# A change to a kernel

A Trainium2 kernel in Tile. Each change is traced through the code before it is run; then its result is given, and at the end why.

## The inputs

From the reference program:

~~~python
D_MODEL = 1024
BATCH = 1
SEQ = 2048
DEPTH = 1
DEC_BATCH = 8
DEC_SEQ = 8
PAST_LEN = 16384
PAGE_SIZE = 128
MIX_WIDTH = D_MODEL
RET_HEADS = 4
RET_DK = (MIX_WIDTH // 2) // RET_HEADS
RET_DV = RET_DK
RET_W = RET_HEADS * RET_DK
HG_HEADS = 4
HG_DK = (MIX_WIDTH - RET_W) // HG_HEADS
HG_DV = HG_DK
HG_W = HG_HEADS * HG_DK
IN_COLS = 4 * RET_W + 4 * HG_W
D_FF = 4 * D_MODEL
CHUNK = 64
ROPE_BASE = 10000.0
NORM_EPS = 1e-6
kernel_name = "retnet_hgrn2_parallel_heads_step"
_drawn_inputs = setup_inputs
def setup_inputs(seed: int = 0) -> dict:
    key = jax.random.key(seed)
    ks = jax.random.split(key, 16)
    f32 = jnp.float32
    nrm = lambda k, shape, s: jax.random.normal(k, shape, f32) * s
    return {
        "x_prompt": nrm(ks[0], (BATCH, SEQ, D_MODEL), 1.0),
        "x_sample": nrm(ks[1], (DEC_BATCH, DEC_SEQ, D_MODEL), 1.0),
        "state_ret": nrm(ks[2], (DEPTH, DEC_BATCH, RET_HEADS, RET_DK, RET_DV), 0.3),
        "state_hgrn": nrm(ks[3], (DEPTH, DEC_BATCH, HG_HEADS, HG_DK, HG_DV), 0.3),
        "norm_mix_w": 1.0 + nrm(ks[4], (DEPTH, D_MODEL), 0.02),
        "w_in": nrm(ks[5], (DEPTH, D_MODEL, IN_COLS), D_MODEL ** -0.5),
        "ret_norm_w": 1.0 + nrm(ks[6], (DEPTH, RET_DV), 0.02),
        "hgrn_norm_w": 1.0 + nrm(ks[7], (DEPTH, HG_DV), 0.02),
        "lb_logits": nrm(ks[8], (DEPTH + 1, HG_W), 0.5),
        "w_out": nrm(ks[9], (DEPTH, MIX_WIDTH, D_MODEL), MIX_WIDTH ** -0.5),
        "norm_ffn_w": 1.0 + nrm(ks[10], (DEPTH, D_MODEL), 0.02),
        "w_up": nrm(ks[11], (DEPTH, D_MODEL, D_FF), D_MODEL ** -0.5),
        "w_down": nrm(ks[12], (DEPTH, D_FF, D_MODEL), D_FF ** -0.5),
        "final_norm_w": 1.0 + nrm(ks[13], (D_MODEL,), 0.02),
    }
def setup_inputs(seed=0):
    import zlib
    import numpy as np
    out = dict(_drawn_inputs(seed))
    spreads = {}
    factors = {'ret_norm_w': 6.779, 'hgrn_norm_w': 6.822, 'norm_ffn_w': 3.486, 'final_norm_w': 2.737}
    for name, (base, spread) in spreads.items():
        noise = np.random.default_rng([zlib.crc32(name.encode()), seed]).standard_normal(out[name].shape)
        drawn = base * np.exp(spread * noise) if base else spread * noise
        out[name] = __import__('jax').numpy.asarray(drawn.astype(out[name].dtype))
    for name, factor in factors.items():
        out[name] = (out[name] * factor).astype(out[name].dtype)
    return out
~~~

## The kernel

This version passes the check below. Parts that the changes do not touch are left out, as marked.

~~~python
import heapq
from collections import deque
from contextlib import ExitStack
import numpy as np
import concourse.bass as bass
from concourse import mybir
F32 = mybir.dt.float32
F32R = mybir.dt.float32r
U8 = mybir.dt.uint8
AF = mybir.ActivationFunctionType
ALU = mybir.AluOpType
P = 128
D = 1024
KB = D // P
SEQ = 2048
NSEQ = 8
SLEN = 8
NS = NSEQ * SLEN
PAST = 16384
H = 4
DK = 128
FF = 4096
# ... lines 23 to 34 stand in the diff
NLV = len(LEVELS) + 2
GAM = [1.0 - 2.0 ** (-5.0 - h) for h in range(H)]
GROUPS = ((0, 0, 512), (0, 512, 512), (0, 1024, 512), (NS, 1536, 512))
NT = NS + SEQ
NFG = 3
WT = 1024
HALF = WT // 2
NQ = FF // (4 * P)
NO = NQ // 2
PAIRS = ((5, 4), (0, 1), (7, 3))
NBP = len(PAIRS) * H
W_BP = 0
W_V = W_BP + 2 * NBP
W_O = W_V + 2 * H
W_UQ0 = W_O + 8
# ... lines 50 to 56 stand in the diff
PLACE = PLACE_OF = {name: q for q, name in QUARTER.items()}
A_PLACE = {"A11": 0, "A12": 1, "A21": 2, "A22": 3}
PRODUCTS = (("A11", "B11"), ("S2", "T2"), ("A12", "B21"), ("S3", "T3"), ("S1", "T1"), ("A22", "T4"), ("S4", "B22"))
OCTET = (("A11", "B11", True, ("U",)), ("A12", "B21", False, ((0, 0),)), ("S1", "T1", True, ((1, 1),)),
         ("S4", "B22", False, ((0, 1),)), ("S3", "T3", True, ((1, 1),)), ("A22", "T4", False, ((1, 0),)),
         ("S2", "T2", True, ("U",)))
LAST_OCTET = (("A11", "B11", True, ("U", (0, 0))), ("S2", "T2", True, ("U",)), ("S1", "T1", True, ((1, 1),)),
              ("S4", "B22", False, ((0, 1),)), ("S3", "T3", True, ((1, 1),)), ("A22", "T4", False, ((1, 0),)),
              ("A12", "B21", True, ((0, 0),)))
STEPS = ((("B11",), ("B11",)), (("B21",), ("B21",)), (("B12",), ("+T1", "T1")), (("B22",), ("B22", "+T3")),
         ((), ("T3", "+T2")), ((), ("+T4", "T4")), ((), ("T2",)))
LAST_STEPS = ((("B11", "B12"), ("B11", "+T1")), (("B22",), ("+T3", "+T2", "T2")), ((), ("T1",)), ((), ("B22",)),
              (("B21",), ("T3",)), ((), ("+T4", "T4")), ((), ("B21",)))
N_ORDER = (0, 1, 4, 5, 2, 3, 6, 7)
C_ID = 0
C_RM = C_ID + P
C_RS = C_RM + H * P
C_GQ = C_RS + H * P
C_GS = C_GQ + H * P
C_KS = C_GS + H * NS
C_KSS = C_KS + H
C_SM = C_KSS + H
NCONST = C_SM + 4
V_MIX, V_FFN, V_FIN, V_RN, V_HN, V_LB = 0, 8, 16, 24, 25, 26
NVEC = V_LB + 2 * H
def in_groups(sample, prompt):
    out = []
    for ns, p0, n in GROUPS:
        out += [sample[:ns], prompt[p0:p0 + n]]
    return np.concatenate(out, 0)
def constants():
    c = np.zeros((P, NCONST), np.float64)
    c[:, C_ID:C_ID + P] = np.eye(P)
    s = np.arange(P)[:, None]
    t = np.arange(P)[None, :]
    sc = DK ** -0.5
    same = (s // SLEN == t // SLEN) & (s < NS) & (t < NS)
# ... lines 94 to 120 left out
def lay_out_weights(w_in, w_out, w_up, w_down):
# ... lines 122 to 135 left out
    for ps in ((0, 1), (2, 3)):
        bl = [wo[kind, p, :, n] for n in N_ORDER for p in ps for kind in (1, 0)]
# ... lines 138 to 153 left out
    return w
class _Lazy:
    def __init__(self, table, key):
        self.table, self.key = table, key
    def __getitem__(self, i):
        return self.table[self.key][i]
class Kernel:
    def __init__(self, tc, I, O):
        self.tc, self.nc, self.I, self.O = tc, tc.nc, I, O
        self.agenda, self.n_at, self.now = [], 0, 0
    def at(self, when, fn, *a):
        heapq.heappush(self.agenda, (when, self.n_at, fn, a))
        self.n_at += 1
    def later(self, ticks, fn, *a):
        self.at(self.now + ticks, fn, *a)
    def tick(self):
        self.now += 1
        while self.agenda and self.agenda[0][0] <= self.now:
            _, _, fn, a = heapq.heappop(self.agenda)
            fn(*a)
    def flush(self):
        while self.agenda:
            when, _, fn, a = heapq.heappop(self.agenda)
            self.now = max(self.now, when)
            fn(*a)
    def get(self, dt=F32):
        return self.sl.tile([P, self.slab], dt, tag=self.tags[0], name="slab")
    def fetch(self, dst, src):
        i = self.nc.sync.dma_start(dst, src)
        if self.ordered:
            self.tc.keep_in_program_order(i)
    def load(self):
        return self.ld.tile([P, self.slab], F32, tag=self.tags[1], name="ld")
    def getr(self):
        return self.get(F32R)
# ... lines 189 to 196 stand in the diff
                self.plan_pair(kind, 3 * p + 1)
                if p in (0, H - 1):
                    self.plan_pair(kind, 3 * p + 2)
                self.units += [(kind, W_V + 2 * p + j) for j in range(2)]
            self.units += [(kind, W_O + j) for j in range(4 if i else 8)]
        self.n_first = len(self.units)
        self.sums = {}
        for g in range(NFG):
            self.units += [("kept", W_O + 4 + j) for j in range(4)]
            self.units += [("w", W_UQ0 + i) for i in range(4)]
            for t in range(1, NQ):
                self.units += [("x", W_UQ0 + 4 * t, name) for name, _ in PRODUCTS]
            for o in range(NO):
                for name, *_ in LAST_OCTET if o == NO - 1 else OCTET:
                    self.units += [("x", W_DQ0 + 4 * (2 * o + v), name) for v in range(2)]
    def plan_pair(self, kind, bp):
        self.units += [(kind, W_BP + 2 * bp + m) for m in range(2)]
    def raw_tile(self):
# ... lines 215 to 221 stand in the diff
        elif e[0] == "w":
            self.raws[j] = self.feed_raw()
            self.nc.sync.dma_start(self.raws[j], self.I["w"][e[1]])
        elif e[0] == "x":
            self.raws[j] = self.feed_raw()
            src = self.I["w"][e[1] + A_PLACE[e[2]]] if e[2][0] == "A" else self.sums[e[1:]]
            self.nc.sync.dma_start(self.raws[j], src)
    def plan_sums(self, sets, when, pace):
        nc, x = self.nc, {}
        def load(base):
            for name in ("A21", "A22", "A11", "A12"):
                x[name] = self.raw_tile()
                nc.sync.dma_start(x[name], self.I["w"][base + A_PLACE[name]])
        def total(base, name, into, a, op, b):
            nc.vector.tensor_tensor(out=x[into], in0=x[a], in1=x[b], op=op)
            kept = self.sums[base, name] = self.dp.tile([P, WT], F32, name=f"s{base}{name}")
            nc.sync.dma_start(kept, x[into])
        for k, base in enumerate(sets):
            t = when + pace * k
            self.later(t, load, base)
            for j, todo in enumerate((("S1", "A22", "A21", ALU.add, "A22"), ("S3", "A21", "A11", ALU.subtract, "A21"),
                                      ("S2", "A11", "A22", ALU.subtract, "A11"), ("S4", "A12", "A12", ALU.subtract, "A11"))):
                self.later(t + 40 + 6 * j, total, base, *todo)
    def feed_raw(self):
        return self.rp.tile([P, WT], F32, tag="fraw", name="raw", bufs=NFRAW)
    def unit(self, i):
        n, room = len(self.units), 6
        j = i
        while j < n and j <= i + self.ahead:
            room -= 2
            if room < 0 and j > i:
                break
            if j >= self.w_next:
                lead = 4 if j < self.n_first else 7
                while self.w_load < n and self.w_load <= j + lead and (self.feeding or self.w_load < self.n_first + 4):
# ... lines 257 to 263 left out
    def w_tile(self):
        return self.wp.tile([P, WT], F32R, tag="w", name="w", bufs=6)
    def full_unit(self, j, raw, ticks):
        hi, lo = self.wts[j] = self.w_tile(), self.w_tile()
        if j == 0:
            for cut in (slice(0, HALF), slice(HALF, WT)):
# ... lines 270 to 275 left out
    def issue(self, j):
        nc, e = self.nc, self.units[j]
        if e[0] == "kept":
            self.wts[j] = self.w_tile(), self.w_tile()
            for part, kept in zip(self.wts[j], self.kept[e[1]]):
                nc.sync.dma_start(part.bitcast(F32), kept)
        else:
            self.full_unit(j, self.raws.pop(j), 0 if j < 4 else 4)
    def later_part(self, j, ticks):
        if ticks:
            self.later(ticks, self.second_part, j)
# ... lines 287 to 292 left out
    def next_unit(self):
# ... lines 294 to 297 left out
        if e[0] == "keep":
            self.kept[e[1]] = [self.dp.tile([P, WT], F32, name=f"w{e[1]}{part}") for part in ("hi", "lo")]
            for part, kept in zip(r, self.kept[e[1]]):
                self.nc.sync.dma_start(kept, part.bitcast(F32))
# ... lines 302 to 304 left out
    def take(self, n):
        out = []
        for _ in range(n):
            if not self.blocks:
                hi, lo = self.next_unit()
                self.blocks.extend((hi[:, k * P:(k + 1) * P], lo[:, k * P:(k + 1) * P]) for k in range(WT // P))
            out.append(self.blocks.popleft())
        return out
    def proj(self, g, blocks, acts):
        if self.singles:
            out = [(self.bank()[:, :c1 - c0], c0, c1) for c0, c1 in g.pieces]
        else:
            pj = self.bank2()
            out = [(pj[:, i, :c1 - c0], c0, c1) for i, (c0, c1) in enumerate(g.pieces)]
        n = len(blocks)
        for j, ((wh, wl), (ah, al)) in enumerate(zip(blocks, acts)):
            for q, (w, a) in enumerate(((wh, ah), (wh, al), (wl, ah))):
                for ps, c0, c1 in out:
                    self.matmul(ps, w, a[:, c0:c1], start=j == 0 and q == 0, stop=j == n - 1 and q == 2)
        return out
    def cut(self, src, hi, lo, T, lag=0):
        self.nc.scalar.copy(hi[:, :T], src[:, :T])
        second = lambda: self.nc.vector.tensor_tensor(out=lo[:, :T], in0=src[:, :T], in1=hi.bitcast(F32)[:, :T], op=ALU.subtract)
        self.later(lag, second) if lag else second()
    def rsqrt(self, out, src, scratch, eps, n=1):
        self.nc.scalar.activation(scratch, src, AF.Ln, bias=eps, scale=1.0 / n)
        self.nc.scalar.activation(out, scratch, AF.Exp, scale=-0.5)
    def sigmoids(self, *todo):
        with self.soon():
            for out, src in todo:
                self.nc.scalar.activation(out, src, AF.Sigmoid)
            self.tc.keep_in_program_order(self.nc.scalar.preload_act_table_set("natural_log_exp_and_others"))
    def mm(self, cols=512):
        return self.pm.tile([P, 512], F32, tag="mm", name="mm")[:, :cols]
    def build(self):
        nc, tc, I = self.nc, self.tc, self.I
# ... lines 341 to 346 stand in the diff
            self.feeding = False
            self.ordered = True
            self.ahead = 2
            self.wts, self.second, self.kept = {}, {}, {}
            self.blocks = deque()
            self.mix_end = [0, 0]
            self.plan_stream()
            self.vec = cp.tile([P, NVEC], F32, name="vec")
            self.ones = cp.tile([P, P], F32, name="ones")
            self.ones_r = cp.tile([P, P], F32R, name="ones_r")
            nc.vector.memset(self.ones, 1.0)
            nc.vector.tensor_copy(self.ones_r, self.ones)
            eps = cp.tile([P, 2], F32, name="eps")
            nc.vector.memset(eps[:, 0:1], EPS)
# ... lines 361 to 378 stand in the diff
            g.pieces = [(0, g.T)] if g.T <= 512 else [(0, g.T // 2), (g.T // 2, g.T)]
            g.segs = [list(range(first)), list(range(first, nch))]
            gs.append(g)
        return gs
    def mixing_pools(self, ctx):
        tc = self.tc
        self.slab, self.tags = SLAB, ("slab", "ld")
        self.mp = ctx.enter_context(tc.tile_pool(name="mp", bufs=1))
        self.sl = ctx.enter_context(tc.tile_pool(name="sl", bufs=NSLAB))
        self.ld = ctx.enter_context(tc.tile_pool(name="ld", bufs=NLD))
        self.singles = True
        self.pj = ctx.enter_context(tc.tile_pool(name="pj", bufs=4, space=bass.MemoryType.PSUM))
        self.pm = ctx.enter_context(tc.tile_pool(name="pm", bufs=4, space=bass.MemoryType.PSUM))
    def feeding_pools(self, ctx):
        tc = self.tc
        self.singles = False
        self.slab, self.tags = FSLAB, ("fslab", "fld")
        self.sl = ctx.enter_context(tc.tile_pool(name="fsl", bufs=NFSLAB, reuse_waits="tile"))
        self.ld = ctx.enter_context(tc.tile_pool(name="fld", bufs=NFLD, reuse_waits="tile"))
        self.rp = ctx.enter_context(tc.tile_pool(name="rp", bufs=NFRAW, reuse_waits="tile"))
        self.feeding = True
        self.pj = ctx.enter_context(tc.tile_pool(name="pf", bufs=4, space=bass.MemoryType.PSUM, reuse_waits="tile"))
    def bank(self):
# ... lines 402 to 408 stand in the diff
        self.ident = con[:, C_ID:C_ID + P]
        nc.scalar.dma_start(self.vec, self.I["vec"])
        nc.scalar.preload_act_table_set("natural_log_exp_and_others")
        self.norm_start(gs[0])
        self.ahead = 5
        self.unit(0)
        self.reset = cp.tile([P, P + NS], F32, name="reset")
        nc.gpsimd.memset(self.reset, 1.0)
        nc.gpsimd.memset(self.reset[:, P:].rearrange("p (c t) -> p c t", t=SLEN)[:, :, 0:1], 0.0)
        self.S = cp.tile([P, 2 * H, P], F32, name="S")
        self.AT = [[cp.tile([P, 3, P], F32, name=f"AT{j}{i}") for i in range(2)] for j in range(2)]
        self.ATs = [cp.tile([P, P], F32, name=f"ATs{j}") for j in range(2)]
        for a in self.AT[0] + self.AT[1] + self.ATs:
            nc.gpsimd.memset(a, 0.0)
# ... lines 423 to 428 stand in the diff
                    self.next_unit()
# ... lines 430 to 447 stand in the diff
            self.out_proj(g)
            self.ffn(g, fs[i + 1] if i + 1 < NFG else None)
    def gather(self, g, dst, tiles):
        for m, to, at in g.sources:
            self.nc.sync.dma_start(dst[:, to], tiles(m)[:, at])
    def masks(self):
        self.fetch(self.msk.rearrange("p m t -> p (m t)"), self.I["msk"])
    def lower_bounds(self, cp):
        nc = self.nc
        l0, l1 = self.vec[:, V_LB:V_LB + H], self.vec[:, V_LB + H:V_LB + 2 * H]
        t = cp.tile([P, 6, H], F32, name="lbt")
        self.lb = cp.tile([P, H], F32, name="lb")
        self.a1 = cp.tile([P, H], F32, name="a1")
        self.na1 = cp.tile([P, H], F32, name="na1")
        mx, e0, e1, sm = t[:, 0], t[:, 1], t[:, 2], t[:, 3]
        nc.vector.tensor_tensor(out=mx, in0=l0, in1=l1, op=ALU.max)
        nc.vector.tensor_tensor(out=t[:, 4], in0=l0, in1=mx, op=ALU.subtract)
        nc.vector.tensor_tensor(out=t[:, 5], in0=l1, in1=mx, op=ALU.subtract)
        nc.scalar.activation(t[:, 1:3], t[:, 4:6], AF.Exp)
        nc.vector.tensor_tensor(out=sm, in0=e0, in1=e1, op=ALU.add)
        nc.vector.reciprocal(sm, sm)
        nc.vector.tensor_tensor(out=self.lb, in0=e0, in1=sm, op=ALU.mult)
        nc.vector.tensor_scalar(out=self.a1, in0=self.lb, scalar1=-1.0, scalar2=1.0, op0=ALU.mult, op1=ALU.add)
        nc.vector.tensor_scalar(out=self.na1, in0=self.a1, scalar1=-1.0, scalar2=None, op0=ALU.mult)
    def x_block(self, g, kb, start=False):
        s = self.get() if start else self.load()
        o = KB * g.off + kb * g.T
        self.fetch(s[:, :g.T], self.I["x"][:, o:o + g.T])
        return s
    def parts(self, src, n):
        t, half = self.getr(), self.slab // 2
        hi, lo = t[:, :n], t[:, half:half + n] if 2 * n <= self.slab else self.getr()[:, :n]
        self.nc.scalar.copy(hi, src)
        self.nc.vector.tensor_tensor(out=lo, in0=src, in1=hi.bitcast(F32), op=ALU.subtract)
        return hi, lo
# ... lines 483 to 487 left out
    def both_sums(self, g, parts):
        out = []
        for (c0, c1), (hi, lo) in zip(g.pieces, parts):
            ps = self.mm(c1 - c0)
            self.column_sums(ps, hi, lo)
            out.append(ps)
        return out
    def add_square(self, g, acc, src, eng=None):
        nc, T = self.nc, g.T
# ... lines 497 to 502 left out
    def starts(self, g):
        g.h = []
        g.starts = ([0] if g.ns else []) + [g.ns + C * c for c in range(g.n // C)]
        g.part, g.od = {}, {}
    def tables(self, g):
        cs = self.I["cs"].rearrange("p (a t) -> p a t", a=2)
        g.cos, g.sin = self.get(), self.get()
        self.fetch(g.cos[:, :g.T], cs[:, 0, g.off:g.off + g.T])
        self.fetch(g.sin[:, :g.T], cs[:, 1, g.off:g.off + g.T])
    def norm_start(self, g):
        nc, T = self.nc, g.T
        self.starts(g)
        g.post, g.x = True, []
        for kb in range(KB):
            x, hi, lo = self.x_block(g, kb, True), self.getr(), self.getr()
# ... lines 518 to 524 left out
            g.h.append((hi, lo))
            g.x.append(x)
        part = [None, None]
        def square(kb):
            part[kb % 2] = self.add_square(g, part[kb % 2], g.x[kb], nc.vector)
        def both():
            g.sq = part[0]
            nc.vector.tensor_tensor(out=g.sq[:, :T], in0=g.sq[:, :T], in1=part[1][:, :T], op=ALU.add)
        def factor():
            g.rs, ln = self.get(), self.get()
            for c0, c1 in g.pieces:
                sl = slice(c0, c1)
# ... lines 537 to 539 left out
        for kb in range(KB):
            self.at(24 + 2 * kb, square, kb)
        self.at(24 + 2 * KB, both)
        self.later(0, self.tables, g)
        self.later(60, factor)
    def norm_rest(self, g):
        t = dict(enumerate(g.x))
        self.plan_apply(g, t, lambda kb: None, 2, 5)
        g.x = None
    def norm_squares(self, g):
        self.starts(g)
        g.post, x = False, {"sum": None}
        def square(kb):
            x["sum"] = self.add_square(g, x["sum"], self.x_block(g, kb), self.nc.vector)
        def split():
            x["parts"] = self.halves(g, x["sum"])
        def factor():
            g.rs, ln = self.get(), self.get()
            for (c0, c1), parts in zip(g.pieces, x["parts"]):
                ps = self.mm(c1 - c0)
                self.column_sums(ps, *parts)
                self.rsqrt(g.rs[:, c0:c1], ps, ln[:, c0:c1], self.eps, D)
        for kb in range(KB):
            self.later(4 + 4 * kb, square, kb)
        self.later(4 * KB + 12, split)
        self.later(4 * KB + 22, factor)
    def norm_apply(self, g):
        t = {}
        def load(kb):
            t[kb] = self.x_block(g, kb, True)
        self.plan_apply(g, t, load, 1, 9)
        self.later(2, self.tables, g)
    def plan_apply(self, g, t, load, start, pace):
        nc, T = self.nc, g.T
        h = g.h_next = {}
        def scale(kb):
            s = t[kb][:, :T]
            nc.vector.scalar_tensor_tensor(out=s, in0=s, scalar=self.vec[:, V_MIX + kb:V_MIX + kb + 1], in1=g.rs[:, :T],
                                           op0=ALU.mult, op1=ALU.mult)
            hi, lo = h[kb] = self.getr(), self.getr()
            nc.scalar.copy(hi[:, :T], s)
        def rest(kb):
            hi, lo = h[kb]
# ... lines 583 to 589 stand in the diff
        nc = self.nc
        if g.ns:
            g.qm = [self.get(), self.get()]
            for q in g.qm:
                nc.gpsimd.memset(q, 0.0)
        g.o, g.oc = {}, {}
        prev = None
        for p in range(H):
            b = {}
            gates = self.gates(g, p - 1, prev) if p > 1 else ()
            if p == H - 1 and nxt is not None:
                self.norm_squares(nxt)
            if p == 0 and not g.post:
                g.h = [g.h_next[kb] for kb in range(KB)]
                self.plan_sums(*SUMS[g.i])
            self.project(g, p, b, gates)
            self.mixer(g, p, b)
            if p == H - 1:
                self.load_heads(g, (0, 1))
            if p in (0, H - 1):
                self.open_gates(g, self.gates(g, p, b))
            if p == 0 and g.post:
                g.post, g.h = False, [g.h_next[kb] for kb in range(KB)]
            if p == H - 1:
                if nxt is not None:
                    self.norm_apply(nxt)
            self.values(g, p, b)
            prev = b
    def block(self, g):
        return self.proj(g, self.take(KB), g.h)
    def normed(self, g, pj):
        z = self.get()
        for ps, c0, c1 in pj:
            with self.soon():
                if g.post:
# ... lines 625 to 628 left out
    def soon(self):
        return self.tc.high_priority(SOON)
# ... lines 631 to 648 left out
    def gated(self, g, todo):
        for b, key, col, z, sg in todo:
            q = b[key] = self.get()
            self.later(3, lambda q=q, z=z, sg=sg, col=col: self.nc.vector.scalar_tensor_tensor(
# ... lines 653 to 656 left out
    def project(self, g, p, b, gates=()):
        nc, T = self.nc, g.T
        start = p == 0 and g.post
        if start:
# ... lines 661 to 664 left out
            self.flush()
# ... lines 666 to 685 left out
        self.later(3, forget)
        self.later(3, lambda: nc.vector.tensor_tensor(out=hq[:, :T], in0=z[:, :T], in1=sgq[:, :T], op=ALU.mult))
        for i, key in enumerate(("rq", "rk")):
# ... lines 689 to 695 left out
            self.later(5, lambda q=q, xs=xs: nc.vector.tensor_tensor(out=q[:, :T], in0=q[:, :T], in1=xs[:, :T], op=ALU.add))
            b[key] = q
    def values(self, g, p, b):
# ... lines 699 to 701 left out
        for i0 in range(0, len(g.starts), 4):
            part = g.starts[i0:i0 + 4]
            pj = [self.bank() for _ in range(0, len(part), 2)]
            vs = [self.get() for _ in range(0, len(part), 2)]
            for i, s in enumerate(part):
                cut = slice(i % 2 * 256, i % 2 * 256 + 256)
                for kb in range(KB):
                    hh, hl = g.h[kb]
                    cols = slice((kb % 4) * 256, (kb % 4 + 1) * 256)
# ... lines 711 to 718 left out
                else:
                    b["vc"].append(pair)
                if i % 2 or i == len(part) - 1:
                    with self.soon():
                        nc.scalar.copy(v[:, :cut.stop], pj[i // 2][:, :cut.stop])
    def sample_states(self, which, h):
        out = []
        src = self.I["ret_s"] if which == 0 else self.I["hg_s"]
        for i in range(2):
            s = self.load()
            self.nc.sync.dma_start(s[:, :512].rearrange("p (s v) -> p s v", v=P),
                                   src[4 * i:4 * i + 4, h].rearrange("s d v -> d s v"))
            out.append(s)
# ... lines 732 to 743 left out
    def sample_values(self, g, v):
        nc, out = self.nc, []
        for i in range(2):
            r, w = self.load(), self.getr()
# ... lines 748 to 751 left out
            out.append(w)
        return out
    def sample_keys(self, src, scale):
# ... lines 755 to 761 left out
        k, b = self.getr()[:96, :2 * P], slice(32, 64)
# ... lines 763 to 769 left out
    def sample_update(self, w, kt, s0, which, h, decay):
        nc = self.nc
        dst = self.O["ret_s"] if which == 0 else self.O["hg_s"]
        for i in range(2):
            vm = self.getr()
# ... lines 775 to 800 left out
    def mixer(self, g, p, b):
        nc, T, n0 = self.nc, g.T, g.ns
# ... lines 803 to 808 left out
        cols = [slice(n0 + C * c, n0 + C * (c + 1)) for c in range(n)]
        x = {}
        at = lambda t, fn, *a: self.at(t0 + t, fn, *a)
# ... lines 812 to 840 left out
        def kept(i, qk, sg):
# ... lines 842 to 855 left out
        def own_parts():
            x["own_hi"], x["own_lo"] = self.getr(), self.getr()
# ... lines 858 to 907 left out
        def quad_parts():
            x["quad_hi"], x["quad_lo"] = self.getr(), self.getr()
# ... lines 910 to 925 left out
        def level(i, sg):
# ... lines 927 to 931 left out
            else:
                kept(i, x["qk", w], sg)
# ... lines 934 to 993 left out
        def outputs(i, c):
            first = g.p0 == 0 and c == 0
            a = self.seg_cols(g, g.segs[i])[0]
            for hd, S, qd, kt, am in heads():
                dst = x["po", i][hd][:, cols[c].start - a:cols[c].stop - a]
                nc.tensor.matmul(dst, b["vc"][c][hd], am(i, c), start=True, stop=first)
                if not first:
                    nc.tensor.matmul(dst, S, qd[:, cols[c]], start=False, stop=True)
        def states(c):
            first = g.p0 == 0 and c == 0
# ... lines 1004 to 1006 left out
            for hd, S, qd, kt, am in heads():
                psS = ps[:, hd * P:(hd + 1) * P]
                if first:
# ... lines 1010 to 1057 left out
            at(t + 10, sample, 1)
            at(t + 13, sample_state, 1)
            t += 15
        for i, seg in enumerate(g.segs):
            if i:
                at(t, open_seg, i)
            for c in seg:
                at(t + 6, outputs, i, c)
                at(t + chunk, states, c)
                t += chunk
            at(t + 1, gate, i, 0)
            at(t + 1, gate, i, 1)
            at(t + 15, lambda i=i: x["gate", i, 0]())
            at(t + 20, lambda i=i: x["gate", i, 1]())
            t += 4
        at(t + 21, self.spill, g, p)
        self.mix_end[p % 2] = t0 + t
    def gate_norm(self, g, po, a, e, gate, eps, o):
        nc = self.nc
        n = e - a
        sq, og = self.get(), self.get()
        nc.scalar.activation(sq[:, :n], po[:, :n], AF.Square)
        hi, lo = self.parts(sq[:, :n], n)
        nc.vector.tensor_tensor(out=og[:, :n], in0=po[:, :n], in1=gate[:, a:e], op=ALU.mult)
        def rest():
            ps = self.mm(n)
            self.column_sums(ps, hi, lo)
            self.rsqrt(sq[:, :n], ps, sq[:, :n], eps, DK)
            nc.vector.tensor_tensor(out=o[:, a:e], in0=og[:, :n], in1=sq[:, :n], op=ALU.mult)
        return rest
    def spill(self, g, p):
        for hd in range(2):
            g.od[p, hd] = self.dp.tile([P, g.T], F32, name=f"o{g.i}{p}{hd}")
            self.nc.sync.dma_start(g.od[p, hd], g.o[p][hd][:, :g.T])
    def load_heads(self, g, ps):
        for p in ps:
# ... lines 1094 to 1102 stand in the diff
    def pair(self, g, slab):
        return slab[:, :g.T].rearrange("p (i t) -> p i t", i=2)
    def matmul(self, out, w, a, **k):
        self.nc.tensor.matmul(out, w, a, **k)
        self.columns += a.shape[-1]
        while self.columns >= TICK:
            self.columns -= TICK
            self.tick()
    def out_part(self, g):
        acts = [a for p in (0, 1) for a in g.oc[p]]
        for n in N_ORDER:
            x = self.x_block(g, n)
            pj = self.proj(g, self.take(4), acts)
            for ps, c0, c1 in pj:
# ... lines 1117 to 1123 stand in the diff
        g.R, g.B, g.ops = [{}, {}], [{}, {}], [{}, {}]
        for n in N_ORDER:
            m, v, i = n // 4, n // 2 % 2, n % 2
            wf = self.vec[:, V_FFN + n:V_FFN + n + 1]
            part = self.load()
            self.gather(g, part, lambda m: m.part[n])
            pj = self.proj(g, self.take(4), acts)
            for h in range(2):
                name = QUARTER[m, h]
                if i == 0:
                    g.R[v][m, h], g.B[v][name] = self.get(), self.get()
                r = self.pair(g, g.R[v][m, h])[:, i]
                nc.vector.tensor_tensor(out=r, in0=pj[h][0], in1=part[:, h * T2:(h + 1) * T2], op=ALU.add)
                nc.scalar.activation(self.pair(g, g.B[v][name])[:, i], r, AF.Copy, scale=wf)
                if i:
                    hi, lo = self.halve(g, g.B[v], name, g.ops[v])
                    self.later(1 + 6 * v + 6 * h, hi)
                    self.later(8 + 6 * v + 6 * h, lo)
    def halve(self, g, B, name, out):
        def first():
            hi, lo = out[name] = self.getr(), self.getr()
            self.nc.scalar.copy(hi[:, :g.T], B[name][:, :g.T])
        def second():
            hi, lo = out[name]
            self.nc.vector.tensor_tensor(out=lo[:, :g.T], in0=B[name][:, :g.T], in1=hi.bitcast(F32)[:, :g.T],
                                         op=ALU.subtract)
        return first, second
    def block_sum(self, g, B, name):
        a, op, b = T_SUMS[name]
        s = self.get()
        self.nc.vector.tensor_tensor(out=s[:, :g.T], in0=B[a][:, :g.T], in1=B[b][:, :g.T], op=op)
        B[name] = s
    def plan_operands(self, g):
        t = 18
        for v in range(2):
            for name in ("T1", "T3", "T2", "T4"):
                self.later(t, self.block_sum, g, g.B[v], name)
                for d, fn in zip((4, 8), self.halve(g, g.B[v], name, g.ops[v])):
                    self.later(t + d, fn)
                t += 9
    def scale_residual(self, g):
        nc, T, T2 = self.nc, g.T, g.T // 2
# ... lines 1166 to 1184 left out
        for k, (h, v, m) in enumerate((h, v, m) for h in range(2) for v in range(2) for m in range(2)):
            self.later(110 + 20 * k, square, v, m, h)
            self.later(350 + 20 * k, scale, v, m, h)
        for h in range(2):
            self.later(280 + 10 * h, split, h)
            self.later(310 + 10 * h, mean, h)
    def pair_parts(self, g, s, more=None):
# ... lines 1192 to 1196 left out
        both = self.getr()
# ... lines 1198 to 1225 left out
    def up_quad(self, g):
# ... lines 1227 to 1229 left out
        for m in range(2):
            w = [self.next_weight(), self.next_weight()]
            pjs = [self.bank2()[:, :, :T2] for _ in range(2)]
            for v in range(2):
                for i in range(2):
                    for k in range(2):
                        for j in range(2):
                            c = i * 512 + (2 * v + j) * P
                            for q, (a, b) in enumerate(((0, 0), (0, 1), (1, 0))):
                                for h in range(2):
                                    self.matmul(pjs[i][:, h], w[k][a][:, c:c + P],
                                                self.pair(g, g.ops[v][QUARTER[k, h]][b])[:, j],
                                                start=v == k == j == q == 0, stop=v == k == j == 1 and q == 2)
            for h in range(2):
                z[m, h] = self.load()
                for i in range(2):
                    nc.scalar.activation(self.pair(g, z[m, h])[:, i], pjs[i][:, h], AF.Relu)
                self.later(3 + 6 * h, square, (m, h), True)
    def up(self, g, t):
        nc, T, T2 = self.nc, g.T, g.T // 2
        b2 = lambda s: self.pair(g, s)
        todo = iter(PRODUCTS)
        def product(ps, first=True):
            _, op = next(todo)
            hi, lo = self.next_weight()
            for i in range(2):
                for kb in range(KB // 2):
                    ah, al = (b2(s)[:, kb % 2] for s in g.ops[kb // 2][op])
                    cols = slice(i * 512 + kb * P, i * 512 + (kb + 1) * P)
                    for j, (w, a) in enumerate(((hi, ah), (hi, al), (lo, ah))):
                        self.matmul(ps[i], w[:, cols], a, start=first and kb == 0 and j == 0,
                                    stop=kb == KB // 2 - 1 and j == 2, skip_group_check=not first)
        def bank2():
            return self.bank2()[:, :, :T2]
        def parts(ps):
            return [ps[:, i] for i in range(2)]
        def add(out, ps, s):
            nc.vector.tensor_tensor(out=b2(out), in0=ps, in1=b2(s), op=ALU.add)
        p1, u2, u3 = self.get(), self.get(), self.get()
        z = {}
        a = bank2()
        product(parts(a))
        nc.scalar.copy(b2(p1), a)
        b = bank2()
        product(parts(b))
        add(u2, b, p1)
        product(parts(a), first=False)
        z[0, 0] = self.load()
        nc.scalar.activation(b2(z[0, 0]), a, AF.Relu)
        d = bank2()
        product(parts(d))
        add(u3, d, u2)
        c = bank2()
        product(parts(c))
        z[1, 1] = self.load()
        add(z[1, 1], c, u3)
        product(parts(d), first=False)
        z[1, 0] = self.load()
        add(z[1, 0], d, u2)
        product(parts(c), first=False)
        z[0, 1] = self.load()
        add(z[0, 1], c, u2)
        square = self.squares(g, t, z)
        for k, q in enumerate(((0, 0), (1, 1), (1, 0), (0, 1))):
            self.later(2 + 6 * k, square, q, q == (0, 0))
    def plan_octets(self, g):
        plan, g.d = [], []
        for o in range(NO):
            B, d = [{}, {}], [{}, {}]
            g.d.append(d)
            def load(e, name, o=o, B=B):
                s = B[e][name] = self.get()
                self.nc.sync.dma_start(s[:, :g.T], g.u[2 * o + e][PLACE[name]])
            for loads, work in LAST_STEPS if o == NO - 1 else STEPS:
                fns = []
                for n in work:
                    if n[0] == "+":
# ... lines 1307 to 1309 left out
                plan.append(([lambda e=e, n=n, load=load: load(e, n) for n in loads for e in range(2)], fns))
        return plan
    def plan_steps(self, plan, k, t, ticks):
        if k + 3 < len(plan):
            for j, fn in enumerate(plan[k + 3][0]):
                self.later(t + 1 + j, fn)
        if 0 <= k + 2 < len(plan):
            fns = plan[k + 2][1]
            for j, fn in enumerate(fns):
                self.later(t + 2 + (ticks - 2) * j // len(fns), fn)
    def down(self, g, plan, nxt):
        nc, T, T2 = self.nc, g.T, g.T // 2
# ... lines 1322 to 1331 left out
        for o in range(NO):
            last = o == NO - 1
            for A, B, first, into in LAST_OCTET if last else OCTET:
                self.plan_steps(plan, k, 0, 24)
                end = nxt is None and k == 7 * NO - 1
                if last and k % 7 == 3 and nxt is not None:
                    self.load_heads(nxt, (2, 3))
# ... lines 1339 to 1342 left out
                if first:
                    banks = [self.bank2()[:, :, :T2] for _ in range(2)]
                for v in range(2):
                    w = self.next_weight()
                    for i in range(2):
                        for e in range(2):
                            for f in range(2):
                                c = (2 * e + f) * 256 + i * P
                                for q, (a, b) in enumerate(((0, 0), (0, 1), (1, 0))):
                                    self.matmul(banks[v][:, i], w[a][:, c:c + P], self.pair(g, g.d[o][e][B][b])[:, f],
                                                start=first and e == f == q == 0, stop=e == f == 1 and q == 2,
                                                skip_group_check=not first)
# ... lines 1355 to 1360 left out
                if last and A == "S2":
                    for j, (q, v) in enumerate((q, v) for q in ((1, 1), (0, 1), (1, 0)) for v in range(2)):
                        self.later(3 + 6 * j, add_common, v, q)
                k += 1
    def ffn(self, g, nxt):
# ... lines 1366 to 1380 left out
        self.flush()
    def finish(self, g, hs=(0, 1), per=None):
        nc, T, T2 = self.nc, g.T, g.T // 2
# ... lines 1384 to 1405 left out
        pace, wait, gap, each = (3, 8, 6, 3) if per else (4, 8, 10, 5)
        t1 = 1 + pace * len(todo)
        for k, (np_, h) in enumerate(todo):
            self.later(1 + pace * k, square, np_, h)
            self.later(t1 + wait + gap + each * k, out, np_, h)
        for h in hs:
            self.later(t1 + 2 * h, split, h)
            self.later(t1 + wait + 2 * h, factor, h)
    def outputs(self, g, h):
        o = KB * g.off
# ... lines 1416 to 1422 left out
    def finish_last(self, g, h):
# ... lines 1424 to 1441 left out
        def sums(k):
            if k == n_sum:
                x["ps"] = self.bank2()[:, 0, :w]
                for j, part in enumerate(x["parts"]):
                    nc.tensor.matmul(x["ps"], self.ones_r, part, start=j == 0, stop=False)
# ... lines 1447 to 1455 left out
        for k in range(KB):
            self.later(when[k], square, k)
            if k >= n_sum:
                self.later(when[k] + (11 if k < KB - 1 else 5), sums, k)
        self.later(when[-1] + 10, outs)
def kernel(**inputs):
# ... lines 1462 to 1466 left out
    parts, off = [], 0
    for ns, p0, n in GROUPS:
        T = ns + n
        parts.append(x[off:off + T].T.reshape(KB, P, T).transpose(1, 0, 2).reshape(P, KB * T))
        off += T
# ... lines 1472 to 1495 left out
    I = {k: nc.dram_tensor(k, v.shape, mybir.dt.from_np(v.dtype), kind="ExternalInput").ap() for k, v in arrays.items()}
    O = {k: nc.dram_tensor(k, s, F32, kind="ExternalOutput").ap() for k, s in outs.items()}
# ... lines 1498 to 1502 left out
    T = NT // NFG
    y = y.reshape(P, NFG, KB, T).transpose(1, 3, 2, 0).reshape(NT, D)
    samples, prompts, off = [], [], 0
    for ns, p0, n in GROUPS:
        samples.append(y[off:off + ns])
        prompts.append(y[off + ns:off + ns + n])
        off += ns + n
# ... lines 1510 to 1517 left out
~~~

## The check

Each version is built for the chip and then run in the instruction-level simulator with its race detector on. The run must end, and the outputs must be finite and agree with the reference within bounds. A version can fail by a data race, a semaphore race, a deadlock, NaN or inf, wrong values, a read of memory that it has not written, or a refusal by the build. The simulator fills memory that was never written with NaN and refuses most reads of bytes that still belong to an earlier tile. Tile gives a tile its slot at its first write; tiles of one tag take their slots in the order in which the code first writes them, while other ready work may be reordered; a deadlock over slots is found when the kernel is built.

## Change 1, to the kernel above

~~~diff
--- before.py
+++ after.py
@@ -23,12 +23,13 @@
 EPS = 1e-6
 C = 128
 TICK = 704
+LEAD = 18
 SOON = None
 SLAB = 576
-NSLAB = 62
+NSLAB = 52
 NLD = 4
 FSLAB = 704
-NFSLAB = 44
+NFSLAB = 36
 NFLD = 4
 NRAW, NFRAW = 6, 16
 LEVELS = (64, 32, 16, 8, 4, 2)
@@ -50,7 +51,7 @@
 W_DQ0 = W_UQ0 + 4 * NQ
 NW = W_DQ0 + 4 * NQ
 SETS = [W_UQ0 + 4 * t for t in range(1, NQ)] + [W_DQ0 + 4 * t for t in range(NQ)]
-SUMS = {1: (SETS[:3], 30, 180), 2: (SETS[3:7], 30, 130), 3: (SETS[7:], 30, 75)}
+SUMS = {1: (SETS[:3], 200, 130), 2: (SETS[3:7], 30, 130), 3: (SETS[7:], 30, 75)}
 T_SUMS = {"T1": ("B12", ALU.subtract, "B11"), "T3": ("B22", ALU.subtract, "B12"), "T2": ("T3", ALU.add, "B11"),
           "T4": ("B21", ALU.subtract, "T2")}
 QUARTER = {(0, 0): "B11", (0, 1): "B12", (1, 0): "B21", (1, 1): "B22"}
@@ -189,8 +190,10 @@
     def plan_stream(self):
         self.units = []
         for i in range(len(GROUPS)):
-            kind = "kept" if i else "keep"
             for p in range(H):
+                kind = ("keep" if i == 1 else "kept") if i else "w"
+                if p or i > 1:
+                    kind = "kept" if i else "keep"
                 if p > 1:
                     self.plan_pair(kind, 3 * p - 1)
                 self.plan_pair(kind, 3 * p)
@@ -215,7 +218,7 @@
         return self.mp.tile([P, WT], F32, tag="raw", name="raw", bufs=NRAW)
     def load_raw(self, j):
         e = self.units[j]
-        if e[0] == "keep":
+        if e[0] == "keep" or e[0] == "w" and not self.feeding:
             self.raws[j] = self.raw_tile()
             for cut in (slice(0, HALF), slice(HALF, WT)) if j == 0 else (slice(0, WT),):
                 self.fetch(self.raws[j][:, cut], self.I["w"][e[1]][:, cut])
@@ -341,6 +344,7 @@
         with ExitStack() as ctx:
             cp = ctx.enter_context(tc.tile_pool(name="cp", bufs=1))
             self.wp = ctx.enter_context(tc.tile_pool(name="wp", bufs=3))
+            self.oc = ctx.enter_context(tc.tile_pool(name="oc", bufs=8))
             self.dp = ctx.enter_context(tc.tile_pool(name="dp", bufs=1, space=bass.MemoryType.DRAM))
             self.w_next = self.w_load = self.w_use = 0
             self.columns, self.raws = 0, {}
@@ -361,18 +365,19 @@
             nc.vector.memset(eps[:, 1:2], EPS * DK)
             self.eps, self.eps_h = eps[:, 0:1], eps[:, 1:2]
             gs = self.groups(GROUPS)
+            fs = self.feed_groups(gs)
             with ExitStack() as mixing:
                 self.mixing_pools(mixing)
-                self.mix_all(gs)
+                self.mix_all(gs, fs[0])
             with ExitStack() as feeding:
                 self.feeding_pools(feeding)
-                self.feed_all(gs)
+                self.feed_all(fs)
     def groups(self, sizes):
         gs, off = [], 0
         for ns, p0, n in sizes:
             g = type("G", (), {})()
             g.i, g.ns, g.p0, g.n, g.T, g.off = len(gs), ns, p0, n, ns + n, off
-            g.sources = [(g, slice(0, g.T), slice(0, g.T))]
+            g.sources, g.feed = [(g, slice(0, g.T), slice(0, g.T))], False
             off += g.T
             nch = n // C
             first = nch // 2
@@ -402,7 +407,7 @@
         return self.pj.tile([P, 512], F32, tag="pj", name="pj")
     def bank2(self):
         return self.pj.tile([P, 2, 512], F32, tag="pj", name="pj")
-    def mix_all(self, gs):
+    def mix_all(self, gs, first):
         nc, cp = self.nc, self.mp
         con = self.con = cp.tile([P, NCONST], F32, name="con")
         self.msk = cp.tile([P, 2 * NLV, P], U8, name="msk")
@@ -423,6 +428,8 @@
         self.lower_bounds(cp)
         for i, g in enumerate(gs):
             self.mix(g, gs[i + 1] if i + 1 < len(gs) else None)
+            if i == len(gs) - 1:
+                self.load_heads(first, (2, 3))
             self.out_part(g)
             if i == 0:
                 for _ in range(4):
@@ -430,18 +437,17 @@
         self.flush()
         nc.sync.dma_start(self.O["ret_p"].rearrange("h d v -> d h v"), self.S[:, :H])
         nc.sync.dma_start(self.O["hg_p"].rearrange("h d v -> d h v"), self.S[:, H:])
-    def feed_all(self, gs):
+    def feed_groups(self, gs):
         fs, T = [], NT // NFG
         for i in range(NFG):
             g = type("G", (), {})()
-            g.i, g.T, g.off, g.oc = i, T, T * i, {}
+            g.i, g.T, g.off, g.oc, g.feed = i, T, T * i, {}, True
             g.pieces = [(0, T // 2), (T // 2, T)]
             g.sources = [(m, max(m.off, g.off), min(m.off + m.T, g.off + T)) for m in gs]
             g.sources = [(m, slice(a - g.off, b - g.off), slice(a - m.off, b - m.off)) for m, a, b in g.sources if a < b]
             fs.append(g)
-        with self.soon():
-            self.load_heads(fs[0], (2, 3))
-            self.flush()
+        return fs
+    def feed_all(self, fs):
         for i, g in enumerate(fs):
             if i:
                 self.finish(fs[i - 1])
@@ -583,7 +589,7 @@
             nc.vector.tensor_tensor(out=lo[:, :T], in0=t.pop(kb)[:, :T], in1=hi.bitcast(F32)[:, :T], op=ALU.subtract)
         order = (0, 4, 1, 5, 2, 6, 3, 7)
         for i, kb in enumerate(order):
-            self.later(start + pace * i, load, kb)
+            self.later(max(0, start + pace * i - LEAD), load, kb)
             self.later(start + 4 + pace * i, scale, kb)
             self.later(start + 7 + pace * i, rest, kb)
     def mix(self, g, nxt):
@@ -1094,9 +1100,11 @@
             g.oc[p] = []
             for hd in (1, 0):
                 self.later(1 + 3 * len(g.oc[p]) + 6 * (p % 2), self.load_head, g, p, hd)
-                g.oc[p].append((self.getr(), self.getr()))
+                g.oc[p].append((self.oc_tile(g), self.oc_tile(g)))
+    def oc_tile(self, g):
+        return self.oc.tile([P, FSLAB], F32R, tag="oc", name="oc") if g.feed else self.getr()
     def load_head(self, g, p, hd):
-        s = self.get()
+        s = self.raw_tile() if g.feed and not self.feeding else self.get()
         self.gather(g, s, lambda m: m.od[p, hd])
         hi, lo = g.oc[p][1 - hd]
         self.cut(s, hi, lo, g.T, 2)
@@ -1117,7 +1125,7 @@
                 with self.soon():
                     self.nc.vector.tensor_tensor(out=x[:, c0:c1], in0=ps, in1=x[:, c0:c1], op=ALU.add)
             g.part[n] = self.dp.tile([P, g.T], F32, name=f"r{g.i}{n}")
-            self.nc.sync.dma_start(g.part[n], x[:, :g.T])
+            self.later(5, self.nc.sync.dma_start, g.part[n], x[:, :g.T])
     def out_proj(self, g):
         nc, T2 = self.nc, g.T // 2
         acts = [a for p in (2, 3) for a in g.oc[p]]
~~~

### Trace

1. The hunks, in order.
- a. `LEAD = 18` is new; `NSLAB` 62 to 52, `NFSLAB` 44 to 36 (tags "slab", "fslab").
- b. `SUMS[1]` starts at tick 200 with pace 130 (tag "raw", DRAM `self.sums`).
- c. `plan_stream`: unit kinds for p = 0 of groups 0 and 1.
- d. `load_raw`: kind "w" uses `raw_tile()` while not feeding.
- e. New pool `oc`, 8 slots of [128, 704] F32R, open over both phases.
- f. `fs` is built before mixing; `g.feed` is new.
- g. `load_heads(first, (2, 3))` moves from `feed_all` to just before `out_part` of the last group; its `flush` goes.
- h. `plan_apply` loads come up to 18 ticks earlier (tag "slab").
- i. `oc_tile`; `load_head` stages through "raw" during mixing.
- j. The store of `g.part[n]` is put off by 5 ticks (tag "ld", DRAM).

2. Space. Mixing frees 10 × 576 × 4 = 23,040 bytes per partition and `oc` adds 8 × 704 × 4 = 22,528: a net fall of 512. Feeding frees 8 × 2,816 = 22,528 and adds 22,528. Neither phase grows.

3. Hunks c, d. Kinds: i=0, p=0 gives "w"; i=0, p>0 "keep"; i=1, p=0 "keep"; i=1, p>0 "kept"; i>1 "kept". Is a "kept" unit issued without a stored copy? The p=0 units are kept by group 1 and first reread by group 2. The `W_O` line uses the last `kind` (p=3): "keep" for i=0 with 8 units, so the feed's `("kept", W_O + 4 + j)` finds them. `issue` sends every kind but "kept" to `full_unit` with `self.raws.pop(j)`, and `load_raw` fills `raws[j]` by "keep or (w and not feeding)". Unit 0 keeps its two-half load. `self.rp` does not exist in mixing, but the guard `self.w_load < self.n_first + 4` admits only the four "kept" units past `n_first`. The number of units is unchanged.

4. Hunk b. Group 1, p=0 now draws weight raws from the 6 "raw" slots, and `plan_sums.load` holds 4. The start at 200 moves those four later; sets fall at 200, 330, 460. The four are released by `total` at t+40..t+58, which depend only on their own loads. The sums are first read in feeding, after `mix_all`'s `flush`. No cycle is visible here.

5. Hunk g, who writes what `load_head` reads. `fs[0]` has T = 2112/3 = 704 and off = 0. Group offsets are 0, 512, 1024, 1536. Its `sources` are group 0 columns 0..512 and group 1 columns 0..192. `gather` reads `m.od[2, hd]` and `m.od[3, hd]` of groups 0 and 1. `spill` of group 1, p=3 is placed at `t + 21` after that mixer and fires long before group 3 ends, so the keys exist and the DRAM tiles are written. `load_head` calls fire at +1, +4, +7, +10 ticks inside `out_part`, with `self.feeding` False, so `s = raw_tile()`, 1024 wide, holds 704 columns (a 576 slab would not). `cut` writes `hi[:, :704]` on ScalarE and `lo` two ticks later on VectorE, the same operand types as before. Four raw tiles of 6; the last sum set of group 3 comes from lines partly dependent on `NQ` = 8: `SETS[7:]` is 8 sets at 30..555, each freed by its own adds, so a wait for a slot ends.

6. Hunks e, i, the 8 "oc" slots. `load_heads` makes 2 × 2 × 2 = 8 tiles per feed group: the pool is exactly full. All of `fs[0]`'s are read in `out_proj(fs[0])`. `down` calls `self.load_heads(nxt, (2, 3))` in the last octet of group i; the previous eight were last read in `out_proj(g)`, long done. `out_proj` reads `g.oc[p]` through `proj` over pieces (0,352), (352,704), all written by `cut`. The removed `flush` is covered by the `self.flush()` in `mix_all`, which traces all four loads and their lagged `lo` halves before feeding opens. The pool lacks `reuse_waits="tile"`, and `wp` spans both phases without it. The ordering of reuse is left to Tile.

7. Hunk j. Can a reader be traced before the delayed store? `g.part[n]` is read only in `out_proj`'s `gather`, after `mix_all`'s `flush`. The arguments are bound at the `later` call, so each n stores its own `x`. The adds into `x` are traced before the store, so the dependency stands.

8. Hunk j, the "ld" slots (4). One n of `out_part` runs 4 blocks × 3 matmuls × T columns: 6,144 columns for T=512, about 8.7 ticks; 6,912 for T=576, about 9.8. The store of n fires 5 ticks into the matmuls of n+1, after `x_block(n+1)` is fetched. Live in trace order: x(n), x(n+1). The fetch of x(n+2) is traced after store(n). Two of four slots, plus other `load()` users: `norm_squares` fired during p=3 of `mix`, and `sample_states` and `sample_values` in group 3, whose bodies are partly left out. The last store of groups 0..2 fires early in the next `mix`; its slot is freed by a store that waits only on the add. `fetch` keeps program order among fetches when `ordered`; the store is not a `fetch`, and it needs only x(n), so no cycle forms from the printed lines.

9. Hunk h. `norm_apply`: start 1, pace 9; loads at max(0, 9i − 17) = 0, 0, 1, 10, 19, 28, 37, 46; scales at 5, 14, ..., 68; rests at 8, ..., 71. Each load still precedes its scale. `later(0, ...)` fires at the next tick, before tick 5. In `norm_rest` the load is a no-op. From the third on, each x slab lives about 18 ticks longer, two more slabs at a time.

10. Hunk a, slot pressure in mixing. At the end of p=3: `g.h` 16 slabs, `g.oc` for p 0, 1 8 slabs, `h_next` growing to 16, x about 3, cos/sin 2, `rs`, head outputs and mixer temporaries. `g.h` is freed after `values` (about 35 ticks of matmul), while `h_next` fills over 71 ticks into `out_part`, so the two sixteens overlap in part. The mixer's own count sits in left-out lines; the peak against 52 cannot be formed.

11. Feeding: 36 "fslab" slots. The 8 `oc` tiles left this tag, so at `out_proj` and in the last octet the balance is even. During `up` the old version held no oc tiles, so it loses 8 there. Live: R 8, ops 8 names × 2 v × 2 = up to 28 for the seven operands in `PRODUCTS`, plus p1, u2, u3 would be 39. This exceeds 36 if all sit in "fslab" for all of `up`.

12. Testing step 11. The sum 8 + 28 + 3 depends on whether R stays resident and on where `plan_operands` is called; `scale_residual` and `ffn` are left out. B12 is also halved in `out_proj`, and sources B and T are live while the sums form: 8 R + 8 B + 16 parts + 8 oc = 40 in the old `out_proj`, 32 now. Later the parts reach 32 with T1..T4, and 32 + 8 R + 3 + temporaries would sit at 43 to 44 in the old pool; B12's four parts free after `up_quad`, giving 39. Whether R is spilled to DRAM is not printed, so 39 against 36 is neither confirmed nor excluded.

13. Weighing. No certain fault follows from the printed lines: reads of `od` and `part` have writers, shapes fit, space does not grow. The open risk is a slot deadlock at build, in "fslab" during `up` (step 12) or "slab" (step 10). In "fslab" the printed operands alone, 28 parts live through every `up(g, t)`, with p1, u2, u3 make 31; the residual's 8 tiles, needed again by `finish`, raise it to 39 unless moved out by unseen lines. With 31 certain and 39 only conditional, the printed lines show no overflow. The riskiest new access is the `gather` into a "raw" tile in `load_head`, closed by `spill` writing `od` earlier. The forecast is a pass, with deadlock the main alternative.

Verdict before the run: it passes the check (chance of passing: 57 in 100).

### Result

The version deadlocked.

~~~text
DeadlockException: Deadlock detected!
Tile slab_13362 (needed by I-13363, InstTensorTensor from kernel.py::1162) is waiting for a slot of tag 'fslab' of pool 'fsl' (bufs=36); all of that tag's slots are held by slab_12824, slab_12828, slab_12876, slab_12877, slab_12905, slab_12909, slab_12957, slab_12958, slab_12973, slab_12974, slab_12987, slab_12991, slab_13052, slab_13053, slab_13065, slab_13066, slab_13069, slab_13138, slab_13139, slab_13153, slab_13154, slab_13178, slab_13179, slab_13202, slab_13203, slab_13226, slab_13227, slab_13268, slab_13269, slab_13300, slab_13301, slab_13324, slab_13325, slab_13338, slab_13348, slab_13 [cut]
Tile w_13584 (needed by I-13586, InstTensorCopy from kernel.py::276) is waiting for a slot of tag 'w' (without tag= or offset=, a tile's tag is its name) of pool 'wp' (bufs=6); all of that tag's slots are held by w_13410, w_13411, w_13517, w_13518, w_13549, w_13550.
Tile raw_13905 (needed by I-13906, InstDMACopy from kernel.py::231) is waiting for a slot of tag 'fraw' of pool 'rp' (bufs=16); all of that tag's slots are held by raw_13254, raw_13259, raw_13408, raw_13446, raw_13479, raw_13515, raw_13547, raw_13582, raw_13614, raw_13653, raw_13694, raw_13731, raw_13767, raw_13799, raw_13834, raw_13869.
If the tiles on a line above must be live at the same time, raise bufs= for their tag or give some of them another tag.
  line 1507, in kernel: with _tile.TileContext(nc) as tc:
~~~

## Trying a fix

Step 11 found it: the message's 'fslab' (bufs=36) is full, and `slab_13362` is the sum that `block_sum` writes. The eight residual slabs do stay resident, so `NFSLAB = 36` is the fault. Restoring 44 needs 22,528 bytes; six fewer 'fraw' slots give 24,576.

~~~diff
--- before.py
+++ after.py
@@ -30,7 +30,7 @@
 NLD = 4
 FSLAB = 704
-NFSLAB = 36
+NFSLAB = 44
 NFLD = 4
-NRAW, NFRAW = 6, 16
+NRAW, NFRAW = 6, 10
 LEVELS = (64, 32, 16, 8, 4, 2)
 NLV = len(LEVELS) + 2
~~~

With 44 slots and the head tiles in their own pool, 'fslab' has at least the room of the passing version. Feeding's pools shrink by 2,048 bytes per partition. The risk is 'fraw' at 10: the stream reads seven units ahead and each raw is freed by its own two parts, so waits should end. A mixing fault or a race may still be hidden behind the deadlock, which weighs a little. Chance of passing: 85 in 100.

The patched version passed the check.

The run confirms that 44 slots cure the deadlock and that ten "fraw" slots suffice for this check; the patched version was not run on a chip. It gives up six raw buffers of prefetch, so raw loads can run less far ahead of their use. That the residual stays resident was read from the message's ids, since `scale_residual` is partly left out. In `plan_operands`, some T parts could instead use the "oc" slots idle after `out_proj`, which is untested.

## Why change 1 failed

The rule comes from the message and the code: tiles live together cannot outnumber their tag's `bufs`. The peak that stopped the build comes before the `p1, u2, u3` of step 11. The waiting sum is likely T4 of v = 1.

The likely holders, read from the id pattern:
- 8 `g.R` tiles
- 12 hi/lo parts of B11, B21 and B22 (B12's are already free)
- 8 parts of T1..T4 for v = 0
- 6 parts of T1, T3 and T2 for v = 1
- the two sources of `"T4": ("B21", ALU.subtract, "T2")`

That is 8 + 12 + 8 + 6 + 2 = 36, and the sum needs slot 37. The two sources cannot free before it runs. The parts serve every `up`, and the first `up` itself needs T4, so none of them frees in time. The waits on "w" and "fraw" likely follow from the stalled matmuls. Before the change, 44 slots covered this peak.

On a chip. The build stops while the instructions are being ordered, so no program exists and nothing reaches a chip.

The trace in hindsight. Steps 11 and 12 reached the right pool and counted 39 against 36. Step 13 then dropped the count: "With 31 certain and 39 only conditional, the printed lines show no overflow." It treated `g.R` as possibly spilled, though no printed line spills it. The printed tail of `scale_residual` schedules work per `(v, m, h)` at `110 + 20 * k` and `350 + 20 * k`, which points to R staying resident. With R resident, 8 + 28 parts already fill all 36 slots.

No step ran `plan_operands` by hand. Its last `block_sum`, at 18 + 7 × 9 = 81 ticks after the call, holds B21, T2 and its own output before the T4 parts of v = 1 exist. That peak comes before the one that the trace named. The patched version's 44 slots cover both.

Step 11's "8 names × 2 v × 2 = up to 28" is miswritten: eight names give 32, and the seven in `PRODUCTS` give 28.

To carry over. When a change lowers a tag's `bufs`, count that tag's live tiles at each allocation, including an instruction's sources and output together, as in `block_sum`. Count a long-lived tile as resident unless the printed lines show that its last use comes earlier.
